# A change to a kernel

A Trainium2 kernel in Tile for eight cores. Each change is traced through the code before it is run; then its result is given, and at the end why.

## The inputs

From the reference program:

~~~python
D_MODEL = 1024
BATCH = 1
SEQ = 1024
DEPTH = 1
HEAD_DIM = 64
HEADS_PER_GROUP = 8
DILATED_GROUPS = ((128, 1), (512, 4), (2048, 16))
N_ATTN_HEADS = HEADS_PER_GROUP * len(DILATED_GROUPS)
ATTN_QKV_WIDTH = N_ATTN_HEADS * HEAD_DIM
ATTN_OUT_WIDTH = HEADS_PER_GROUP * HEAD_DIM
N_FOURIER_GROUPS = 4
FOURIER_GROUP_DIM = 128
FOURIER_WIDTH = N_FOURIER_GROUPS * FOURIER_GROUP_DIM
D_FF = 4 * D_MODEL
NUM_BUCKETS = 32
REL_MAX_DISTANCE = 1024
Q_OFF = 0
K_OFF = Q_OFF + ATTN_QKV_WIDTH
V_OFF = K_OFF + ATTN_QKV_WIDTH
F_OFF = V_OFF + ATTN_QKV_WIDTH
GA_OFF = F_OFF + FOURIER_WIDTH
GF_OFF = GA_OFF + D_MODEL
IN_WIDTH = GF_OFF + D_MODEL
DEEPNORM_ALPHA = (2 * DEPTH) ** 0.25
DEEPNORM_BETA = (8 * DEPTH) ** -0.25
LN_EPS = 1e-5
NEG_INF = -1e30
kernel_name = "hybrid_fourier_dilated_attn_encoder"
_drawn_inputs = setup_float32
def setup_float32(seed: int = 0) -> dict:
    key = jax.random.key(0)
    ks = jax.random.split(key, 16)
    f32 = jnp.float32
    nrm = lambda k, shape, scale: jax.random.normal(k, shape, f32) * scale
    return {
        "x": nrm(ks[0], (BATCH, SEQ, D_MODEL), 1.0),
        "rel_bias": nrm(ks[1], (NUM_BUCKETS, N_ATTN_HEADS), 0.1),
        "w_in": nrm(ks[2], (DEPTH, D_MODEL, IN_WIDTH), D_MODEL ** -0.5),
        "w_fourier_out": nrm(ks[3], (DEPTH, FOURIER_WIDTH, D_MODEL), DEEPNORM_BETA * FOURIER_WIDTH ** -0.5),
        "w_attn_out": nrm(ks[4], (DEPTH, ATTN_OUT_WIDTH, D_MODEL), DEEPNORM_BETA * ATTN_OUT_WIDTH ** -0.5),
        "w_out": nrm(ks[5], (DEPTH, D_MODEL, D_MODEL), DEEPNORM_BETA * D_MODEL ** -0.5),
        "ln1_g": 1.0 + nrm(ks[6], (DEPTH, D_MODEL), 0.02),
        "ln1_b": nrm(ks[7], (DEPTH, D_MODEL), 0.02),
        "w_up": nrm(ks[8], (DEPTH, D_MODEL, D_FF), D_MODEL ** -0.5),
        "b_up": nrm(ks[9], (DEPTH, D_FF), 0.02),
        "w_down": nrm(ks[10], (DEPTH, D_FF, D_MODEL), DEEPNORM_BETA * D_FF ** -0.5),
        "b_down": nrm(ks[11], (DEPTH, D_MODEL), 0.02),
        "ln2_g": 1.0 + nrm(ks[12], (DEPTH, D_MODEL), 0.02),
        "ln2_b": nrm(ks[13], (DEPTH, D_MODEL), 0.02),
    }
def setup_float32(seed=0):
    import zlib
    import numpy as np
    out = dict(_drawn_inputs(seed))
    spreads = {}
    factors = {'rel_bias': 8.0,
     'w_attn_out': 3.436,
     'ln1_b': 2.766,
     'b_up': 4.658,
     'b_down': 3.946,
     'ln2_g': 2.889,
     'ln2_b': 2.747}
    for name, (base, spread) in spreads.items():
        noise = np.random.default_rng([zlib.crc32(name.encode()), seed]).standard_normal(out[name].shape)
        drawn = base * np.exp(spread * noise) if base else spread * noise
        out[name] = __import__('jax').numpy.asarray(drawn.astype(out[name].dtype))
    for name, factor in factors.items():
        out[name] = (out[name] * factor).astype(out[name].dtype)
    return out
def setup_inputs():
    return {k: jnp.asarray(v).astype(jnp.bfloat16) for k, v in setup_float32(0).items()}
~~~

## The kernel

This version passes the check below. Lines that stand in the diff are not repeated here, as marked.

~~~python
import math
import numpy as np
import ml_dtypes
import concourse.bass as bass
from concourse import mybir
from concourse.masks import make_identity
BF = mybir.dt.bfloat16
F32 = mybir.dt.float32
ACT = mybir.ActivationFunctionType
OP = mybir.AluOpType
GROUPS = [list(range(8))]
ALPHA = 2.0 ** 0.25
EPS = 1e-5
NEG = -1e30
W = 384
CORES = ("core_a", "core_b", "hbm")
def input_shard_spec():
    return {
        "w_fourier_out": (None, None, CORES),
        "w_attn_out": (None, None, CORES),
        "w_up": (None, None, CORES),
        "b_up": (None, CORES),
        "w_down": (None, CORES, None),
    }
def _buckets(rel):
    n = np.abs(rel)
    n_f = np.maximum(n, 1).astype(np.float32)
    large = 8 + (np.log(n_f / 8) / math.log(1024 / 8) * 8).astype(np.int32)
    large = np.minimum(large, 15)
    return (np.where(rel > 0, 16, 0) + np.where(n < 8, n, large)).astype(np.int32)
def _bias_onehot():
    oh = np.zeros((33, 6, W), np.float32)
    for g, d in enumerate((1, 4, 16)):
        for rev in range(2):
            i = np.arange(W)
            rel = (192 - i) if rev else (i - 192)
            if g < 2:
                b, ok = _buckets(rel * d), np.abs(rel) <= 64
            else:
                b, ok = _buckets(rel // 2 * d), (rel % 2 == 0) & (np.abs(rel) <= 126)
            oh[b[ok], 2 * g + rev, i[ok]] = 1.0
# ... lines 42 to 55 stand in the diff
    t = np.stack([np.cos(a) / 32, np.sin(a) / 32], 0)
    return t.reshape(1024, 512).astype(ml_dtypes.bfloat16)
def _f32_consts():
    signs = ((1, 1, 1, 1), (1, -1, 1, -1), (1, 1, -1, -1), (1, -1, -1, 1))
    c = np.zeros((4, 128, 128), np.float32)
    for j, sg in enumerate(signs):
        for b in range(4):
            for b2 in range(4):
                for t in range(32):
                    c[j, 32 * b + t, 32 * b2 + t] = sg[b] / 4
    return np.ascontiguousarray(c.transpose(1, 0, 2)).reshape(128, 512)
def _red_onehot():
    c = np.zeros((128, 2, 32), np.float32)
    for s in range(2):
        for p in range(128):
            c[p, s, 16 * s + p % 16] = 1.0
    return c.reshape(128, 64).astype(ml_dtypes.bfloat16)
def _alt():
    r = np.where(np.arange(512) % 2 == 0, 1.0, -1.0) / 32
    return r.reshape(1, 512).astype(ml_dtypes.bfloat16)
def _weave(a, b):
    n, m = len(a), len(b)
    j = 0
    for i, f in enumerate(a):
        f()
        while j < m and (j + 1) * n <= (i + 1) * m:
            b[j]()
            j += 1
# ... lines 84 to 90 stand in the diff
    out = outs[0]
    pid = nc.sync.partition_id()
    oh_d = nc.inline_tensor(_bias_onehot(), name="oh_d")
    cd_d = nc.inline_tensor(_chan_dft(), name="cd_d")
    sd_d = nc.inline_tensor(_seq_dft(), name="sd_d")
# ... lines 96 to 101 stand in the diff
        tc.psum_pool(name="ps", bufs=1) as ps,
        tc.tile_pool(name="dr", bufs=1, space=bass.MemoryType.DRAM) as dr,
        nc.allow_non_contiguous_dma(reason="small strided loads"),
        nc.allow_low_precision(reason="bf16 max"),
    ):
        def mm_tile(dt=F32, n=512):
            return ps.tile([128, n], dt, name="mm", tag="mm", bufs=3)
        def s_tile():
            return ps.tile([128, 512], F32, name="s", tag="s", bufs=3)
        def acc_tile():
# ... lines 112 to 122 stand in the diff
            out=tab[0:32],
            in_=ins["rel_bias"].rearrange("b (g h) -> b g h", h=8)[:, :, bass.ds(pid, 1)].rearrange("b g o -> b (g o)"),
# ... lines 125 to 149 stand in the diff
        K = sb.tile([65, 3, 1024], BF, name="K")
        nc.gpsimd.memset(K[64:65], 1.0)
        mhalf = sb.tile([128, 2], F32, name="mhalf")
        nc.gpsimd.memset(mhalf[:], -0.5)
        svs = [sb.tile([128, 2, 8], F32, name=f"sv{i}") for i in range(6)]
        for sv in svs:
# ... lines 156 to 163 stand in the diff
        nc.sync.dma_start(out=alc[:], in_=al_d[0:1, 0:128].rearrange("o p -> p o"))
        wg = sb.tile([128, 8, 2, 128], BF, name="wg")
        for i in range(2):
            nc.sync.dma_start(out=wg[:, :, i, :], in_=w_in[:, :, 5120 + 1024 * i:6144 + 1024 * i][:, :, bass.ds(pid * 128, 128)])
        sd = sb.tile([128, 2, 4, 512], BF, name="sd", tag="sdd")
# ... lines 169 to 175 stand in the diff
        for h in range(2):
            for c in range(4):
                nc.sync.dma_start(
                    out=xr[32 * c:32 * c + 32, h],
                    in_=ins["x"][0, 512 * h:512 * h + 512, 256 * c:256 * c + 256][bass.ds(pid * 64, 64), :].rearrange("(q t) f -> t q f", q=2))
        gb = sb.tile([128, 5, 256], BF, name="gb")
        for i, nm in enumerate(("ln1_g", "ln1_b", "b_down", "ln2_g", "ln2_b")):
            for c in range(4):
                nc.sync.dma_start(out=gb[32 * c:32 * c + 32, i, :], in_=ins[nm][0:1, 256 * c:256 * c + 256].to_broadcast([32, 256]))
        bu16 = sb.tile([128, 4], BF, name="bu16")
        nc.sync.dma_start(out=bu16[:], in_=ins["b_up"][0].rearrange("(m p) -> p m", p=128))
        fc = sb.tile([128, 512], F32, name="fc")
        nc.sync.dma_start(out=fc[:], in_=fc_d[:, :])
        ro = sb.tile([128, 2, 32], BF, name="ro")
        nc.sync.dma_start(out=ro[:].rearrange("p s t -> p (s t)"), in_=ro_d[:, :])
        wu = sb.tile([128, 8, 512], BF, name="wu")
# ... lines 192 to 231 stand in the diff
                return t[:, 128 * i:128 * i + 128]
            if g == 1:
                s = 512 * (i // 4) + i % 4
                return t[:, s:s + 509:4]
            return t[:, i:i + 1017:8]
        mall = sb.tile([128, 24], F32, name="mall")
        def first_pass(g, i, dst):
            if g == 0:
                lo, hi = max(0, 128 * i - 64), min(1024, 128 * i + 192)
                kk, b0 = K[0:64, 0, lo:hi], lo - (128 * i - 64)
                bias = BT[:, 0, b0:b0 + hi - lo]
                n = hi - lo
            elif g == 1:
                h, r = divmod(i, 4)
                kk = K[0:64, 1, r + 4 * 64 * h:r + 4 * (64 * h + 191) + 1:4]
                bias = BT[:, 2, 64 - 64 * h:256 - 64 * h]
                n = 192
            else:
                kk = toks(K[0:64, 2, :], 2, i)
# ... lines 251 to 264 stand in the diff
            def mm(i, k):
                nc.tensor.matmul(p[:, 64 * i:64 * i + 64], toks(xT[:, k, :], g, i), wv[:, k, g, :], start=k == 0, stop=k == 7, skip_group_check=True)
                if i == 7 and k == 7:
                    nc.scalar.copy(V[:, g, :, 0:64], p[:].rearrange("p (i c) -> p i c", i=8))
            return [lambda i=i, k=k: mm(i, k) for i in range(8) for k in range(8)]
        def run(*lists):
# ... lines 271 to 294 stand in the diff
                nc.tensor.matmul(p[:], wg[:, k, i, :], xT[:, k, 512 * h:512 * h + 512], start=k == 0, stop=k == 7)
# ... lines 296 to 315 stand in the diff
            nc.vector.tensor_tensor(
# ... lines 317 to 330 stand in the diff
            nc.tensor.matmul(pz[:, 256 + 64 * t:320 + 64 * t], uo[:, 128 * t:128 * t + 128], cd[:, 64:128], start=True, stop=True, skip_group_check=True)
        pz1 = sm_tile([1, 64])
        nc.tensor.matmul(pz1[:], u_sb[:, 512:513], cd[:, 0:64], start=True, stop=True)
        zc = sb.tile([128, 4, 64], BF, name="zc")
        zs = sb.tile([128, 4, 64], BF, name="zs")
        zn = sb.tile([128, 4, 64], BF, name="zn")
# ... lines 337 to 345 stand in the diff
            nc.tensor.matmul(pf[0][64:128, :], zc[:, t, :], sd[:, 0, t, :], start=t == 0, stop=False, skip_group_check=True)
            nc.tensor.matmul(pf[1][0:64, :], zc[:, t, :], sd[:, 0, t, :], start=t == 0, stop=False, skip_group_check=True)
        for t in range(4):
            nc.tensor.matmul(pf[0][64:128, :], zn[:, t, :], sd[:, 1, t, :], start=False, stop=False, skip_group_check=True)
            nc.tensor.matmul(pf[1][0:64, :], zs[:, t, :], sd[:, 1, t, :], start=False, stop=False, skip_group_check=True)
        nc.tensor.matmul(pf[0][64:128, :], z1[:], al[:], start=False, stop=True, skip_group_check=True)
        nc.tensor.matmul(pf[1][0:64, :], z1[:], al[:], start=False, stop=True, skip_group_check=True)
        pe = sm_tile([64, 1])
        for t in range(4):
            nc.tensor.matmul(pe[:], zc[:, t, :], alc[:], start=t == 0, stop=False)
        nc.tensor.matmul(pe[:], z1[:], al[:, 0:1], start=False, stop=True)
# ... lines 357 to 362 stand in the diff
                lo, hi = max(512 * h, 128 * j - 64), min(512 * h + 512, 128 * j + 192)
                if lo < hi:
                    b0 = lo - (128 * j - 64)
                    r.append((0, j, hi - lo, BT[:, 1, b0:b0 + hi - lo], (lo, 1)))
            for rr in range(4):
                for kt in range(2):
                    lo, hi = max(128 * h, 128 * kt - 64), min(128 * h + 128, 128 * kt + 192)
                    b0 = lo - (128 * kt - 64)
                    r.append((1, kt * 4 + rr, hi - lo, BT[:, 3, b0:b0 + hi - lo], (rr + 4 * lo, 4)))
            for i in range(8):
                r.append((2, i, 64, BT[:, 5, 64 + 64 * h:128 + 64 * h], (512 * h + i, 8)))
            return r
        def view(t, start, step, n):
            return t[:, start:start + step * (n - 1) + 1:step] if step > 1 else t[:, start:start + n]
        def pack(regs):
            banks, cur, used = [], [], 0
            for r in regs:
                if used + r[2] > 512 or (cur and cur[0][0][0] != r[0]):
                    banks.append((cur, used))
                    cur, used = [], 0
                cur.append((r, used))
# ... lines 384 to 390 stand in the diff
            def scores(bi):
                regs, used = banks[bi]
                st = s_tile()
                for (g, kt, n, bias, (s0, sp)), o in regs:
                    nc.tensor.matmul(st[:, o:o + n], ident[:], bias, start=True, stop=False, skip_group_check=True)
                    nc.tensor.matmul(st[:, o:o + n], toks(K[0:65, g, :], g, kt), view(Q[0:65, g, :], s0, sp, n), start=False, stop=True, skip_group_check=True)
                pt = wk.tile([128, 512], BF, name="pt", tag="pt", bufs=3)
                nc.scalar.activation(pt[:, 0:used], st[:, 0:used], ACT.Exp, scale=0.125)
                pts.append(pt)
            def values(bi):
                regs, used = banks[bi]
                for ri, ((g, kt, n, bias, (s0, sp)), o) in enumerate(regs):
                    nc.tensor.matmul(
                        view(acc[:], s0 - 512 * h, sp, n), V[:, g, kt, :], pts[bi][:, o:o + n],
                        start=bi == 0 and ri == 0, stop=bi == len(banks) - 1 and ri == len(regs) - 1, skip_group_check=True)
            nb = len(banks)
            for b in range(nb + 2):
                if b < nb:
# ... lines 409 to 422 stand in the diff
            for r in range(8):
                nc.tensor.matmul(ya[:], wy[0:64, r, :], big[0:64, r, c], start=r == 0, stop=r == 7)
                nc.tensor.matmul(yf[:], wy[64:128, r, :], big[64:128, r, c], start=r == 0, stop=r == 7)
            m1 = wk.tile([128, 512], BF, name="m1", tag="m1", bufs=1)
            m2 = wk.tile([128, 512], BF, name="m2", tag="m2", bufs=1)
            mg = sb.tile([128, 512], BF, name=f"mg{h}")
            nc.vector.scalar_tensor_tensor(m1[:], tgs[h, 0][:], 1.0, ya[:], OP.add, OP.mult)
# ... lines 430 to 445 stand in the diff
            for q in range(nq):
# ... lines 447 to 455 stand in the diff
            for q in range(nq):
                nc.vector.scalar_tensor_tensor(dst[:, q, :], t[:, q, :], rstd[:, q:q + 1], gb[:, gi + 1, :], OP.mult, OP.add)
        hss = [sb.tile([128, 2, 256], BF, name=f"hs{h}") for h in range(2)]
        hls = [sb.tile([128, 8, 64], BF, name=f"hl{h}") for h in range(2)]
        hbs = [sb.tile([128, 2, 256], F32, name=f"hb{h}") for h in range(2)]
        def out_proj(h):
            po = acc_tile()
            for q in range(2):
                for r in range(8):
                    for c in range(4):
                        nc.tensor.matmul(
                            po[32 * c:32 * c + 32, 256 * q:256 * q + 256], mTs[h][:, r, 32 * q:32 * q + 32], wo[:, r, 256 * c:256 * c + 256],
                            start=r == 0, stop=r == 7, skip_group_check=True)
# ... lines 469 to 476 stand in the diff
                for c in range(2):
                    j = 2 * q + c
                    nc.tensor.transpose(pt[:, j * 128:(j + 1) * 128], hss[h][:, q, c * 128:(c + 1) * 128], ident[:])
            for q in range(2):
                dst = hls[h][:, :, 32 * q:32 * q + 32].rearrange("p (b c) t -> p c b t", c=2)
                src = pt[:, 256 * q:256 * q + 256].rearrange("p (c b t) -> p c b t", c=2, b=4)
                if q:
# ... lines 484 to 517 stand in the diff
        os_ = sb.tile([128, 4, 256], BF, name="os_")
        h1s = [sb.tile([128, 4, 512], BF, name=f"h1{h}", tag="wqh", bufs=2) for h in range(2)]
        def mlp_up(h, m):
            p = mm_tile()
            for k in range(8):
                nc.tensor.matmul(p[:].rearrange("p (r t) -> p r t", r=8), wu[:, k, m * 128:(m + 1) * 128], hTs[h][:, :, k * 64:(k + 1) * 64], start=k == 0, stop=k == 7)
            a = wk.tile([128, 512], BF, name="a", tag="a")
            nc.scalar.activation(a[:].rearrange("p (s r t) -> p r s t", s=4, r=8), p[:].rearrange("p (r s t) -> p r s t", r=8, s=4), ACT.Relu, bias=bu[:, m:m + 1])
            nc.vector.tensor_tensor(h1s[h][:, m, :], a[:], a[:], OP.mult)
        def mlp_down(cc, h, s):
            d = dd[:, s, :]
            for c in range(2):
                p = mm_tile()
                for m in range(4):
                    nc.tensor.matmul(p[:], h1s[h][:, m, 128 * s:128 * s + 128], wd[:, m, 512 * c:512 * c + 512], start=m == 0, stop=m == 3)
                if c:
                    nc.vector.tensor_copy(d[:, 512:1024], p[:])
                else:
                    nc.scalar.copy(d[:, 0:512], p[:])
            i = 4 * h + s
            inc = cc.remote_dma_broadcast_einops(e_all[:, i, :], d, remote_sem=cc.sems[i], rearrange="R (S t) f -> S (R t) f", sizes={"t": 16})
            cc.wait_inc(cc.sems[i], inc, acquire=[e_all[:, i, :]])
        def reduce(pr, h, s):
            for c in range(4):
# ... lines 542 to 583 stand in the diff
~~~

## The check

Each version is built for the chip and then run in the instruction-level simulator with its race detector on. The run must end, and the outputs must be finite and agree with the reference within bounds. A version can fail by a data race, a semaphore race, a deadlock, NaN or inf, wrong values, a read of memory that it has not written, or a refusal by the build. The simulator fills memory that was never written with NaN and refuses most reads of bytes that still belong to an earlier tile. Tile gives a tile its slot at its first write; tiles of one tag take their slots in the order in which the code first writes them, while other ready work may be reordered; a deadlock over slots is found when the kernel is built. The race detector takes semaphore waits and drains, with what follows from them, as order. Queue order serves between TensorE's matmuls and transposes, except in the row-tile case below; on another engine it does not order a compute instruction's write after an earlier compute instruction's read, whatever the distance. It also counts as data races, when nothing orders them, two engines on one PSUM bank and 32-partition quadrant, reads included; two matmuls from different row tiles of one tiling mode into one bank and quadrant; and two Pool instructions in which different Q7 cores both read or both write the same 16 partitions, the cores being counted from each operand's start partition. A wait on an engine's compute instruction covers its earlier compute instructions. Most reads of SBUF or PSUM bytes last written under another tensor's name are refused, padding included.

## Change 1, to the kernel above

~~~diff
--- before.py
+++ after.py
@@ -42,14 +42,18 @@
             oh[32, 2 * g + rev, i[~ok]] = NEG
     return oh.reshape(33, 6 * W).astype(ml_dtypes.bfloat16)
 def _chan_dft():
-    ch = np.arange(128)[:, None]
-    t = np.zeros((8, 128, 128), np.float64)
+    ch = np.arange(64)[:, None]
+    t = np.zeros((8, 64, 128), np.float64)
     for c in range(8):
-        j = 64 * (c % 2) + np.arange(64)[None, :]
+        j = 2 * np.arange(64)[None, :] + c % 2
         a = 2 * np.pi * ((ch * j) % 128) / 128
         t[c, :, 0:64] = np.cos(a) / math.sqrt(128)
         t[c, :, 64:128] = np.sin(a) / math.sqrt(128)
-    return t.reshape(8 * 128, 128).astype(ml_dtypes.bfloat16)
+    return t.reshape(8 * 64, 128).astype(ml_dtypes.bfloat16)
+def _fold_sign():
+    s = np.ones((8, 128), np.float32)
+    s[1::2] = -1.0
+    return s.reshape(1024, 1)
 def _seq_dft():
     s = np.arange(512)
     a = 2 * np.pi * ((s[:, None] * s[None, :]) % 1024) / 1024
@@ -84,7 +88,7 @@
     for f in b[j:]:
         f()
 def kernel(tc, ins, outs):
-    with tc.manual_schedule(engines={mybir.EngineType.PE}):
+    with tc.manual_schedule(engines={mybir.EngineType.PE, mybir.EngineType.Activation, mybir.EngineType.DVE, mybir.EngineType.Pool}):
         _kernel(tc, ins, outs)
 def _kernel(tc, ins, outs):
     nc = tc.nc
@@ -96,6 +100,7 @@
     fc_d = nc.inline_tensor(_f32_consts(), name="fc_d")
     ro_d = nc.inline_tensor(_red_onehot(), name="ro_d")
     al_d = nc.inline_tensor(_alt(), name="al_d")
+    sg_d = nc.inline_tensor(_fold_sign(), name="sg_d")
     with (
         tc.sbuf_pool(name="sb", bufs=1) as sb,
         tc.sbuf_pool(name="wk", bufs=2) as wk,
@@ -112,11 +117,16 @@
             return ps.tile([128, 512], F32, name="acc", tag="acc", bufs=1)
         def sm_tile(shape, dt=F32):
             return ps.tile(shape, dt, name="sm", tag="sm", bufs=1)
-        wz = sb.tile([128, 128], BF, name="wz")
+        wz = sb.tile([128, 512], BF, name="wz")
         nc.vector.memset(wz[:], 0.0)
-        pw = s_tile()
-        for i in range(40):
-            nc.tensor.matmul(pw[:, 0:128], wz[:], wz[:], start=True, stop=True, skip_group_check=True)
+        def warm(n, w):
+            pw = s_tile()
+            for i in range(n):
+                nc.tensor.matmul(pw[:, 0:w], wz[:, 0:128], wz[:, 0:w], start=True, stop=True, skip_group_check=True)
+        warm(24, 128)
+        w_in = ins["w_in"][0].rearrange("(k p) c -> p k c", p=128)
+        xk = sb.tile([128, 8, 128], BF, name="xk")
+        nc.sync.dma_start(out=xk[:], in_=ins["x"][0].rearrange("(t p) d -> p t d", p=128)[:, :, bass.ds(pid * 128, 128)])
         tab = sb.tile([33, 3], BF, name="tab")
         nc.vector.memset(tab[32:33], 1.0)
         nc.sync.dma_start(
@@ -125,25 +135,37 @@
         )
         oh = sb.tile([33, 6 * W], BF, name="oh", tag="early2")
         nc.scalar.dma_start(out=oh[:], in_=oh_d[:, :])
-        x_all = sb.tile([128, 8, 1024], BF, name="x_all", tag="big")
         wq = sb.tile([128, 8, 3, 128], BF, name="wq", tag="wqh", bufs=2)
         wv = sb.tile([128, 8, 3, 64], BF, name="wv", tag="wqh", bufs=2)
-        w_in = ins["w_in"][0].rearrange("(k p) c -> p k c", p=128)
-        xin = ins["x"][0].rearrange("(t p) d -> t p d", p=128)
         def head_cols(sec, g):
             o = 1536 * sec + 512 * g
             return w_in[:, :, o:o + 512][:, :, bass.ds(pid * 64, 64)]
-        for t in range(4):
-            nc.sync.dma_start(out=x_all[:, t, :], in_=xin[t])
         for g in range(3):
             for c in range(2):
                 nc.sync.dma_start(out=wq[:, :, g, 64 * c:64 * c + 64], in_=head_cols(c, g))
-        for t in range(4, 8):
-            nc.sync.dma_start(out=x_all[:, t, :], in_=xin[t])
         for g in range(3):
             nc.sync.dma_start(out=wv[:, :, g, :], in_=head_cols(2, g))
         ident = sb.tile([128, 128], BF, name="ident")
         make_identity(nc, ident[:])
+        xm = sb.tile([128, 1024], BF, name="xm")
+        xT = sb.tile([128, 8, 1024], BF, name="xT", tag="xt")
+        big = sb.tile([128, 8, 1024], BF, name="bigr", tag="big")
+        mTs = [sb.tile([128, 8, 64], BF, name=f"mTall{h}") for h in range(2)]
+        hTs = [sb.tile([128, 8, 512], BF, name=f"hT{h}") for h in range(2)]
+        cm = tc.collective(replica_groups=GROUPS, shared_outs=[xT[:], big[:], mTs[0][:], mTs[1][:], hTs[0][:]], sems=9)
+        cc = cm.__enter__()
+        def send(i, dst, src, cc=cc, **kw):
+            inc = cc.remote_dma_broadcast_einops(dst, src, remote_sem=cc.sems[i], **kw)
+            cc.wait_inc(cc.sems[i], inc, acquire=[dst])
+        ag = dict(repeat="R p f -> S p R f")
+        px = mm_tile(BF, 1024)
+        for t in range(8):
+            nc.tensor.transpose(px[:, t * 128:(t + 1) * 128], xk[:, t, :], ident[:])
+        nc.vector.tensor_copy(xm[:, 0:256], px[:, 0:256])
+        nc.scalar.copy(xm[:, 256:512], px[:, 256:512])
+        nc.vector.tensor_copy(xm[:, 512:1024], px[:, 512:1024])
+        for i, (a, b) in enumerate(((0, 256), (256, 512), (512, 1024))):
+            send(i, xT[:, :, a:b], xm[:, a:b], **ag)
         V = sb.tile([128, 3, 8, 128], BF, name="V")
         nc.gpsimd.memset(V[:, :, :, 64:128], 1.0)
         Q = sb.tile([65, 3, 1024], BF, name="Q")
@@ -156,8 +178,10 @@
             nc.gpsimd.memset(sv[:], math.sqrt(EPS))
         wf = sb.tile([128, 8, 128], BF, name="wf")
         nc.sync.dma_start(out=wf[:], in_=w_in[:, :, 4608:5120][:, :, bass.ds((pid // 2) * 128, 128)])
-        cd = sb.tile([128, 128], BF, name="cd")
-        nc.sync.dma_start(out=cd[:], in_=cd_d[bass.ds(pid * 128, 128), :])
+        sg = sb.tile([128, 1], F32, name="sg")
+        nc.sync.dma_start(out=sg[:], in_=sg_d[bass.ds(pid * 128, 128), :])
+        cd = sb.tile([64, 128], BF, name="cd")
+        nc.sync.dma_start(out=cd[:], in_=cd_d[bass.ds(pid * 64, 64), :])
         al = sb.tile([1, 512], BF, name="al")
         nc.sync.dma_start(out=al[:], in_=al_d[:, :])
         alc = sb.tile([128, 1], BF, name="alc")
@@ -169,7 +193,9 @@
         nc.sync.dma_start(out=sd[:].rearrange("p f t s -> p (f t) s"), in_=sd_d[:, :].rearrange("(f t p) s -> p (f t) s", f=2, p=128))
         wy = sb.tile([128, 8, 128], BF, name="wy")
         nc.sync.dma_start(out=wy[0:64], in_=ins["w_attn_out"][0].rearrange("(r e) c -> e r c", e=64))
-        nc.sync.dma_start(out=wy[64:128], in_=ins["w_fourier_out"][0].rearrange("(r e) c -> e r c", e=64))
+        for i in range(2):
+            nc.sync.dma_start(
+                out=wy[64:128, i:8:2, :], in_=ins["w_fourier_out"][0].rearrange("(g m p) c -> m p g c", g=4, p=2)[:, i])
         wo = sb.tile([128, 8, 1024], BF, name="wo")
         nc.sync.dma_start(out=wo[:], in_=ins["w_out"][0].rearrange("(k p) c -> p k c", p=128))
         xr = sb.tile([128, 2, 2, 256], BF, name="xr")
@@ -192,40 +218,31 @@
         nc.sync.dma_start(out=wu[:], in_=ins["w_up"][0].rearrange("(k p) c -> p k c", p=128))
         wd = sb.tile([128, 4, 1024], BF, name="wd")
         nc.sync.dma_start(out=wd[:], in_=ins["w_down"][0].rearrange("(k p) c -> p k c", p=128))
-        bu = sb.tile([128, 4], F32, name="bu")
-        nc.gpsimd.tensor_copy(bu[:], bu16[:])
-        xa = sb.tile([128, 2, 512], F32, name="xa")
-        nc.gpsimd.tensor_scalar(xa[:], xr[:].rearrange("p h q f -> p h (q f)"), ALPHA, 0.0, OP.mult, OP.add)
         tabr = sb.tile([33, 3, 128], BF, name="tabr")
         nc.vector.tensor_copy(tabr[:], tab[:].unsqueeze(2).to_broadcast([33, 3, 128]))
         vsb = sb.tile([128, 6, W], BF, name="vsb", tag="early")
         for i in range(6):
             p = mm_tile()
             nc.tensor.matmul(p[:, 0:W], tabr[:, i // 2, :], oh[:, i * W:(i + 1) * W], start=True, stop=True)
-            nc.scalar.activation(vsb[:, i, :], p[:, 0:W], ACT.Copy, scale=8.0)
+            if i % 2:
+                nc.scalar.activation(vsb[:, i, :], p[:, 0:W], ACT.Copy, scale=8.0)
+            else:
+                nc.vector.tensor_scalar(vsb[:, i, :], p[:, 0:W], 8.0, None, OP.mult)
         vdr = dr.tile([6, 128 * W], BF, name="vdr")
         nc.scalar.dma_start(out=vdr[:].rearrange("v (p w) -> p v w", p=128), in_=vsb[:])
         toe = vdr[:, 128:128 + 128 * (W - 1)].rearrange("v (p w) -> p v w", w=W - 1)
         BT = sb.tile([128, 6, 256], BF, name="BT")
         nc.gpsimd.dma_start(out=BT[:], in_=toe[:, :, 0:256])
-        xT = sb.tile([128, 8, 1024], BF, name="xT", tag="xt")
-        def transpose_x(t):
-            p = mm_tile(BF, 1024)
-            for k in range(8):
-                nc.tensor.transpose(p[:, k * 128:(k + 1) * 128], x_all[:, t, k * 128:(k + 1) * 128], ident[:])
-            dst = xT[:, :, t * 128:(t + 1) * 128]
-            src = p[:].rearrange("p (k c) -> p k c", k=8)
-            if t % 2 == 0:
-                nc.vector.tensor_copy(dst, src)
-            else:
-                nc.scalar.copy(dst, src)
+        warm(4, 512)
+        def evac_qk(n, g, p):
+            nc.scalar.copy(Q[0:64, g, n * 512:(n + 1) * 512], p[0:64, :])
+            nc.vector.tensor_copy(K[0:64, g, n * 512:(n + 1) * 512], p[64:128, :])
         def proj_qk(n, g):
             p = mm_tile()
             def mm(k):
                 nc.tensor.matmul(p[:], wq[:, k, g, :], xT[:, k, n * 512:(n + 1) * 512], start=k == 0, stop=k == 7)
                 if k == 7:
-                    nc.scalar.copy(Q[0:64, g, n * 512:(n + 1) * 512], p[0:64, :])
-                    nc.vector.tensor_copy(K[0:64, g, n * 512:(n + 1) * 512], p[64:128, :])
+                    evac_qk(n, g, p)
             return [lambda k=k: mm(k) for k in range(8)]
         def toks(t, g, i):
             if g == 0:
@@ -251,14 +268,18 @@
                 bias = BT[:, 4, 64:192]
                 n = 128
             nc.tensor.matmul(dst[:, 0:n], toks(Q[0:64, g, :], g, i), kk, start=True, stop=True, skip_group_check=True)
-            junk = wk.tile([128, 256], BF, name="junk", tag="junk")
             c = g * 8 + i
-            nc.vector.tensor_tensor_reduce(junk[:, 0:n], dst[:, 0:n], bias, 1.0, NEG, OP.add, OP.max, mall[:, c:c + 1])
+            def reduce():
+                junk = wk.tile([128, 256], BF, name="junk", tag="junk")
+                nc.vector.tensor_tensor_reduce(junk[:, 0:n], dst[:, 0:n], bias, 1.0, NEG, OP.add, OP.max, mall[:, c:c + 1])
+            return reduce
         def first_pass_pairs(g):
             def pair(i):
                 st = s_tile()
-                first_pass(g, i, st[:, 0:256])
-                first_pass(g, i + 1, st[:, 256:512])
+                r0 = first_pass(g, i, st[:, 0:256])
+                r1 = first_pass(g, i + 1, st[:, 256:512])
+                r0()
+                r1()
             return [lambda i=i: pair(i) for i in range(0, 8, 2)]
         def proj_v(g):
             p = mm_tile()
@@ -271,24 +292,21 @@
             for l in lists:
                 for f in l:
                     f()
-        for t in range(4):
-            transpose_x(t)
-        run(proj_qk(0, 0), proj_qk(0, 1), proj_qk(0, 2))
-        for t in range(4, 8):
-            transpose_x(t)
+        pq = [mm_tile() for g in range(3)]
+        for i in range(2):
+            for g in range(3):
+                for k in range(8):
+                    nc.tensor.matmul(pq[g][:, 256 * i:256 * i + 256], wq[:, k, g, :], xT[:, k, 256 * i:256 * i + 256], start=k == 0, stop=k == 7, skip_group_check=True)
+                if i:
+                    evac_qk(0, g, pq[g])
+        fp0, fp1, fp2 = (first_pass_pairs(g) for g in range(3))
         run(proj_qk(1, 0))
-        fp0, fp1, fp2 = (first_pass_pairs(g) for g in range(3))
-        _weave(proj_qk(1, 1), fp0[0:3])
-        _weave(proj_qk(1, 2), fp0[3:4] + fp1[0:2])
+        _weave(proj_qk(1, 1), fp0[0:1])
+        _weave(proj_qk(1, 2), fp0[1:2])
         v0, v1, v2 = proj_v(0), proj_v(1), proj_v(2)
-        _weave(v0, fp1[2:4])
-        _weave(v1 + v2, fp2)
-        u_sb = sb.tile([128, 1024], BF, name="u_sb")
-        def proj_u(n):
-            p = mm_tile()
-            for k in range(8):
-                nc.tensor.matmul(p[:], wf[:, k, :], xT[:, k, n * 512:(n + 1) * 512], start=k == 0, stop=k == 7)
-            nc.scalar.copy(u_sb[:, n * 512:(n + 1) * 512], p[:])
+        _weave(v0 + v1 + v2, fp0[2:] + fp1 + fp2)
+        w64 = sb.tile([128, 8, 64], BF, name="w64")
+        u_sb = sb.tile([64, 1024], BF, name="u_sb")
         def gate(h, i):
             p = mm_tile()
             for k in range(8):
@@ -296,20 +314,33 @@
             tg = sb.tile([128, 512], BF, name=f"tg{h}{i}")
             nc.scalar.activation(tg[:], p[:], ACT.Tanh, scale=0.5)
             return tg
-        proj_u(0)
         mneg = sb.tile([128, 24], BF, name="mneg")
         nc.vector.tensor_scalar(mneg[:], mall[:], -1.0, None, OP.mult)
+        nc.vector.scalar_tensor_tensor(w64[:], wf[:, :, 64:128], sg[:, 0:1], wf[:, :, 0:64], OP.mult, OP.add)
         pm = sm_tile([24, 128], BF)
         nc.tensor.transpose(pm[:], mneg[:], ident[:])
         mT = sb.tile([24, 128], BF, name="mT")
         nc.vector.tensor_copy(mT[:], pm[:])
         mrow = sb.tile([65, 24, 128], BF, name="mrow", tag="early")
         nc.scalar.dma_start(out=mrow[64:65], in_=mT[:])
+        nc.scalar.preload_act_table_set("natural_log_exp_and_others")
+        pu = mm_tile()
+        for k in range(8):
+            for n in range(2):
+                nc.tensor.matmul(pu[64 * n:64 * n + 64, :], w64[:, k, :], xT[:, k, n * 512:(n + 1) * 512], start=k == 0, stop=k == 7, skip_group_check=True)
+        nc.scalar.copy(u_sb[:, 0:512], pu[0:64, :])
+        nc.vector.tensor_copy(u_sb[:, 512:1024], pu[64:128, :])
+        ue = sb.tile([64, 512], BF, name="ue")
+        uo = sb.tile([64, 512], BF, name="uo")
+        nc.gpsimd.memset(uo[:, 0:1], 0.0)
+        nc.gpsimd.tensor_copy(ue[:, 0:1], u_sb[:, 0:1])
+        nc.vector.tensor_tensor(ue[:, 1:512], u_sb[:, 1:512], u_sb[:, 1023:512:-1], OP.add)
+        nc.vector.tensor_tensor(uo[:, 1:512], u_sb[:, 1:512], u_sb[:, 1023:512:-1], OP.subtract)
         mr0 = mrow[64:65, 0:8, :].rearrange("o a b -> o (a b)")
         mr1 = mrow[64:65, 8:16, :].rearrange("o (h r) p -> o h p r", h=2)
         mr2 = mrow[64:65, 16:24, :].rearrange("o r n -> o n r")
         mt = sb.tile([65, 1024], BF, name="mt", tag="early2")
-        for h in range(2):
+        def union_max(h):
             sl = slice(512 * h, 512 * h + 512)
             nc.vector.tensor_tensor(
                 mt[64:65, sl].rearrange("o (p r) -> o p r", r=4), mr0[:, sl].rearrange("o (p r) -> o p r", r=4), mr1[:, h], OP.min)
@@ -317,14 +348,7 @@
                 Q[64:65, 0, sl].rearrange("o (n r) -> o n r", r=8), mt[64:65, sl].rearrange("o (n r) -> o n r", r=8), mr2[:, 64 * h:64 * h + 64, :], OP.min)
             nc.scalar.copy(Q[64:65, 1, sl], Q[64:65, 0, sl])
             nc.vector.tensor_copy(Q[64:65, 2, sl], Q[64:65, 0, sl])
-        proj_u(1)
-        ue = sb.tile([128, 512], BF, name="ue")
-        uo = sb.tile([128, 512], BF, name="uo")
-        nc.gpsimd.memset(uo[:, 0:1], 0.0)
-        nc.gpsimd.tensor_copy(ue[:, 0:1], u_sb[:, 0:1])
-        nc.vector.tensor_tensor(ue[:, 1:512], u_sb[:, 1:512], u_sb[:, 1023:512:-1], OP.add)
-        nc.vector.tensor_tensor(uo[:, 1:512], u_sb[:, 1:512], u_sb[:, 1023:512:-1], OP.subtract)
-        tgs = {(0, 0): gate(0, 0)}
+        tgs = {}
         pz = mm_tile()
         for t in range(4):
             nc.tensor.matmul(pz[:, 64 * t:64 * t + 64], ue[:, 128 * t:128 * t + 128], cd[:, 0:64], start=True, stop=True, skip_group_check=True)
@@ -337,9 +361,9 @@
         z1 = sb.tile([1, 64], BF, name="z1")
         nc.scalar.copy(zc[:].rearrange("p t j -> p (t j)"), pz[:, 0:256])
         nc.vector.tensor_scalar(zn[:].rearrange("p t j -> p (t j)"), pz[:, 256:512], -1.0, None, OP.mult)
+        nc.vector.tensor_copy(z1[:], pz1[:])
         nc.scalar.copy(zs[:].rearrange("p t j -> p (t j)"), pz[:, 256:512])
-        nc.vector.tensor_copy(z1[:], pz1[:])
-        tgs[0, 1] = gate(0, 1)
+        union_max(0)
         aF = sb.tile([128, 1024], BF, name="aF")
         pf = [s_tile(), s_tile()]
         for t in range(4):
@@ -357,6 +381,8 @@
         nc.scalar.copy(aF[64:128, 0:512], pf[0][64:128, :])
         nc.vector.tensor_copy(aF[64:128, 513:1024], pf[1][0:64, 511:0:-1])
         nc.vector.tensor_copy(aF[64:128, 512:513], pe[:])
+        send(3, big[64:128], aF[64:128, :], **ag)
+        union_max(1)
         def regions(h):
             r = []
             for j in range(8):
@@ -384,7 +410,8 @@
                 used += r[2]
             banks.append((cur, used))
             return banks
-        def second_pass(h):
+        def second_pass(h, hooks={}):
+            nc.scalar.preload_act_table_set("natural_log_exp_and_others")
             acc = acc_tile()
             banks = pack(regions(h))
             pts = []
@@ -409,14 +436,12 @@
                     scores(b)
                 if b >= 2:
                     values(b - 2)
-            nc.scalar.preload_act_table_set("natural_log_exp_and_others")
+                if b in hooks:
+                    hooks[b]()
             rec = wk.tile([64, 512], F32, name="rec", tag="rec", bufs=1)
             nc.scalar.activation(rec[:], acc[64:128, :], ACT.Ln)
             nc.scalar.activation(rec[:], rec[:], ACT.Exp, scale=-1.0)
             nc.vector.tensor_tensor(aF[0:64, 512 * h:512 * h + 512], acc[0:64, :], rec[:], OP.mult)
-        big = sb.tile([128, 8, 1024], BF, name="bigr", tag="big")
-        mTs = [sb.tile([128, 8, 64], BF, name=f"mTall{h}") for h in range(2)]
-        hTs = [sb.tile([128, 8, 512], BF, name=f"hT{h}") for h in range(2)]
         def merge(h):
             ya, yf = mm_tile(), mm_tile()
             c = slice(512 * h, 512 * h + 512)
@@ -430,16 +455,21 @@
             nc.vector.scalar_tensor_tensor(m2[:], tgs[h, 1][:], 1.0, yf[:], OP.add, OP.mult)
             nc.vector.tensor_tensor(mg[:], m1[:], m2[:], OP.add)
             return mg
-        def ln_stats(r, nq, sv):
+        def ln_a(r, nq):
             st6 = wk.tile([128, 2, 6], F32, name="st6", tag="st6")
             mv = wk.tile([128, 2, 2], F32, name="mv", tag="mv")
             for q in range(nq):
                 nc.vector.bn_stats(st6[:, q, :], r[:, q, :])
+            for q in range(nq):
                 nc.vector.bn_aggr(mv[:, q, :], st6[:, q, :])
+            return mv
+        def ln_b(mv, nq):
             pst = sm_tile([128, 2, 8])
             nc.tensor.matmul(pst[:, 0:nq, 0:2], fc[:, 0:128], mv[:, 0:nq, :], start=True, stop=True, skip_group_check=True)
             for j in range(3):
                 nc.tensor.matmul(pst[:, 0:nq, 2 + j], fc[:, 128 * (j + 1):128 * (j + 2)], mv[:, 0:nq, 0], start=True, stop=True, skip_group_check=True)
+            return pst
+        def ln_c(r, nq, gi, dst, sv, pst):
             nc.vector.tensor_copy(sv[:, 0:nq, 0:5], pst[:, 0:nq, 0:5])
             vv = wk.tile([128, 2], F32, name="vv", tag="vv")
             jk = wk.tile([128, 4], F32, name="jk", tag="jk")
@@ -447,9 +477,6 @@
                 nc.vector.tensor_tensor_reduce(jk[:], sv[:, q, 2:6], sv[:, q, 2:6], 1.0, sv[:, q, 1:2], OP.mult, OP.add, vv[:, q:q + 1])
             rstd = wk.tile([128, 2], F32, name="rstd", tag="rstd")
             nc.gpsimd.tensor_tensor(rstd[:, 0:nq], vv[:, 0:nq], mhalf[:, 0:nq], OP.pow)
-            return rstd
-        def ln_apply(r, nq, gi, dst, sv):
-            rstd = ln_stats(r, nq, sv)
             t = wk.tile([128, 2, 256], F32, name="lnt", tag="lnt", bufs=1)
             for q in range(nq):
                 nc.vector.scalar_tensor_tensor(t[:, q, :], r[:, q, :], sv[:, q, 0:1], gb[:, gi, :], OP.subtract, OP.mult)
@@ -469,8 +496,6 @@
             r1 = wk.tile([128, 2, 256], F32, name="r1", tag="r1")
             nc.vector.scalar_tensor_tensor(r1[:].rearrange("p q f -> p (q f)"), po[:], 0.5, xa[:, h, :], OP.mult, OP.add)
             return r1
-        def ln1(h, r1):
-            ln_apply(r1, 2, 0, hss[h], svs[h])
         def ln1_t(h):
             pt = mm_tile(BF, 512)
             for q in range(2):
@@ -484,34 +509,32 @@
                     nc.scalar.copy(dst, src)
                 else:
                     nc.vector.tensor_copy(dst, src)
+        def residual2(h):
             for q in range(2):
                 nc.vector.scalar_tensor_tensor(hbs[h][:, q, :], hss[h][:, q, :], ALPHA, gb[:, 2, :], OP.mult, OP.add)
+        a2a = dict(rearrange="R p S t -> S p R t")
         second_pass(0)
-        with tc.collective(
-            replica_groups=GROUPS, shared_outs=[big[:], mTs[0][:], mTs[1][:], hTs[0][:], hTs[1][:]], sems=7
-        ) as cc:
-            def send(i, dst, src, **kw):
-                inc = cc.remote_dma_broadcast_einops(dst, src, remote_sem=cc.sems[i], **kw)
-                cc.wait_inc(cc.sems[i], inc, acquire=[dst])
-            ag = dict(repeat="R p f -> S p R f")
-            send(0, big[64:128], aF[64:128, :], **ag)
-            send(1, big[0:64, :, 0:512], aF[0:64, 0:512], **ag)
-            second_pass(1)
-            send(2, big[0:64, :, 512:1024], aF[0:64, 512:1024], **ag)
-            mg = merge(0)
-            send(3, mTs[0][:], mg[:].rearrange("p (s t) -> p s t", s=8), rearrange="R p S t -> S p R t")
-            tgs[1, 0] = gate(1, 0)
-            tgs[1, 1] = gate(1, 1)
-            r1 = out_proj(0)
-            ln1(0, r1)
-            mg = merge(1)
-            send(4, mTs[1][:], mg[:].rearrange("p (s t) -> p s t", s=8), rearrange="R p S t -> S p R t")
+        send(4, big[0:64, :, 0:512], aF[0:64, 0:512], **ag)
+        bu = sb.tile([128, 4], F32, name="bu")
+        nc.gpsimd.tensor_copy(bu[:], bu16[:])
+        xa = sb.tile([128, 2, 512], F32, name="xa")
+        nc.gpsimd.tensor_scalar(xa[:], xr[:].rearrange("p h q f -> p h (q f)"), ALPHA, 0.0, OP.mult, OP.add)
+        tgs[0, 0] = gate(0, 0)
+        tgs[0, 1] = gate(0, 1)
+        mg = merge(0)
+        send(5, mTs[0][:], mg[:].rearrange("p (s t) -> p s t", s=8), **a2a)
+        tgs[1, 0] = gate(1, 0)
+        r1 = out_proj(0)
+        mv = ln_a(r1, 2)
+        tgs[1, 1] = gate(1, 1)
+        pst = ln_b(mv, 2)
+        ln_c(r1, 2, 0, hss[0], svs[0], pst)
+        def half0_h():
             ln1_t(0)
-            send(5, hTs[0][:], hls[0][:].rearrange("p b t -> p (b t)"), **ag)
-            r1 = out_proj(1)
-            ln1(1, r1)
-            ln1_t(1)
-            send(6, hTs[1][:], hls[1][:].rearrange("p b t -> p (b t)"), **ag)
+            send(6, hTs[0][:], hls[0][:].rearrange("p b t -> p (b t)"), **ag)
+        second_pass(1, {4: half0_h})
+        send(7, big[0:64, :, 512:1024], aF[0:64, 512:1024], **ag)
+        residual2(0)
         e_all = sb.tile([128, 8, 1024], BF, name="e_all", tag="xt")
         oa = sb.tile([128, 4, 8, 256], BF, name="oa", tag="big")
         dd = sb.tile([128, 4, 1024], BF, name="dd", tag="sdd")
@@ -542,42 +565,65 @@
                 nc.tensor.matmul(
                     pr[32 * c:32 * c + 32, 0:256], ro[:, s % 2, :], e_all[:, 4 * h + s, 256 * c:256 * c + 256],
                     start=s % 2 == 0, stop=s % 2 == 1, skip_group_check=True)
-        def finish(cc, h, q, pr):
-            i = 2 * h + q
+        def fin_a(h, q, pr):
             r2 = wk.tile([128, 1, 256], F32, name="r2", tag="r2")
             nc.vector.tensor_tensor(r2[:, 0, :], pr[:, 0:256], hbs[h][:, q, :], OP.add)
-            ln_apply(r2, 1, 3, os_[:, i:i + 1, :], svs[2 + i])
-            inc = cc.remote_dma_broadcast_einops(oa[:, i], os_[:, i, :], remote_sem=cc.sems[8 + i], repeat="R p f -> S p R f")
-            cc.wait_inc(cc.sems[8 + i], inc, acquire=[oa[:, i]])
+            return r2, ln_a(r2, 1)
+        def fin_c(cc, h, q, r2, pst):
+            i = 2 * h + q
+            ln_c(r2, 1, 3, os_[:, i:i + 1, :], svs[2 + i], pst)
+            send(8 + i, oa[:, i], os_[:, i, :], cc=cc, **ag)
             for c in range(4):
                 o = out[0, 512 * h:512 * h + 512, 256 * c:256 * c + 256].rearrange("(r q t) f -> q t r f", r=8, q=2)
-                (nc.sync if c % 2 else nc.scalar).dma_start(out=o[q], in_=oa[32 * c:32 * c + 32, i])
-        with tc.collective(replica_groups=GROUPS, shared_outs=[e_all[:], oa[:]], sems=12, stream="mlp") as cc:
-            for m in range(4):
-                mlp_up(0, m)
-            for s in range(4):
-                mlp_down(cc, 0, s)
-            mlp_up(1, 0)
+                (nc.scalar if c % 2 and i == 3 else nc.sync).dma_start(out=o[q], in_=oa[32 * c:32 * c + 32, i])
+        mlp_up(0, 0)
+        mg = merge(1)
+        send(8, mTs[1][:], mg[:].rearrange("p (s t) -> p s t", s=8), **a2a)
+        cm.__exit__(None, None, None)
+        mlp_up(0, 1)
+        mlp_up(0, 2)
+        r1 = out_proj(1)
+        mv = ln_a(r1, 2)
+        mlp_up(0, 3)
+        pst = ln_b(mv, 2)
+        ln_c(r1, 2, 0, hss[1], svs[1], pst)
+        with tc.collective(replica_groups=GROUPS, shared_outs=[e_all[:], oa[:], hTs[1][:]], sems=13, stream="mlp") as cc:
+            mlp_down(cc, 0, 0)
+            mlp_down(cc, 0, 1)
+            ln1_t(1)
+            send(12, hTs[1][:], hls[1][:].rearrange("p b t -> p (b t)"), cc=cc, **ag)
+            residual2(1)
+            mlp_down(cc, 0, 2)
             pr = s_tile()
             reduce(pr, 0, 0)
             reduce(pr, 0, 1)
-            mlp_up(1, 1)
-            finish(cc, 0, 0, pr)
+            r2, mv = fin_a(0, 0, pr)
+            mlp_down(cc, 0, 3)
+            pst = ln_b(mv, 1)
+            fin_c(cc, 0, 0, r2, pst)
+            mlp_up(1, 0)
             pr = s_tile()
             reduce(pr, 0, 2)
             reduce(pr, 0, 3)
+            r2, mv = fin_a(0, 1, pr)
+            mlp_up(1, 1)
+            pst = ln_b(mv, 1)
+            fin_c(cc, 0, 1, r2, pst)
             mlp_up(1, 2)
-            finish(cc, 0, 1, pr)
             mlp_up(1, 3)
             mlp_down(cc, 1, 0)
             mlp_down(cc, 1, 1)
             mlp_down(cc, 1, 2)
             pr = s_tile()
             reduce(pr, 1, 0)
+            reduce(pr, 1, 1)
             mlp_down(cc, 1, 3)
-            reduce(pr, 1, 1)
-            pr2 = s_tile()
-            reduce(pr2, 1, 2)
-            finish(cc, 1, 0, pr)
-            reduce(pr2, 1, 3)
-            finish(cc, 1, 1, pr2)
+            r2, mv = fin_a(1, 0, pr)
+            pst = ln_b(mv, 1)
+            fin_c(cc, 1, 0, r2, pst)
+            pr = s_tile()
+            reduce(pr, 1, 2)
+            reduce(pr, 1, 3)
+            r2, mv = fin_a(1, 1, pr)
+            pst = ln_b(mv, 1)
+            fin_c(cc, 1, 1, r2, pst)
~~~

### Trace

1. Hunks in order.
- `_chan_dft` becomes (8,64,128) with `j = 2*m + c%2`; `_fold_sign` is new.
- `manual_schedule` now names PE, Activation, DVE and Pool. `sg_d` is a new inline tensor.
- `wz` widens to 512; `warm` uses tag "s"; `xk` replaces `x_all`.
- `xm`, `px` (tag "mm"), and an early collective with 9 semaphores sharing `xT`, `big`, both `mTs` and `hTs[0]`; three sends gather `xT`.
- `sg` [128,1], `cd` [64,128], and `wy[64:128, i:8:2]`.
- `vsb` is evacuated by ACT and DVE; `evac_qk`; `first_pass` returns its reduce; `pq` is three "mm" tiles.
- `w64`, `pu` and `u_sb` [64,1024] are new forms; `union_max` becomes a function.
- Send 3 moves up; `second_pass` gains hooks; layer norm is split into `ln_a`, `ln_b`, `ln_c`.
- The tail is reordered; the second collective has 13 semaphores and shares `hTs[1]`.

2. Does the folded transform keep its value? For channel ch+64 the angle grows by pi*j, so cos and sin gain (-1)^j. Core c has j of parity c%2. `s[1::2] = -1.0` on an (8,128) array gives rows 128c..128c+127 the sign of odd c, and `sg_d[bass.ds(pid * 128, 128), :]` takes exactly those. `w64` = wf[64:128]*sg + wf[0:64]. The sign is right on cores 0, 1 and 7.

3. Output weights: core r holds group r//2 (`(pid // 2) * 128`) and frequencies 2m + r%2. The source `"(g m p) c -> m p g c"` at p=i yields row 128g+2m+i, and lands in `wy[64+m, 2g+i]`. `merge` reads `wy[64:128, r]` with r = 2g+i. For r=3, m=5 this is row 128+11, frequency 11 of group 1. The permutation agrees.

4. Shapes after the fold. `pu[64*n:64*n+64]` gets lhsT [128,64] and 512 columns, one bank. The groups n=0 and n=1 interleave, each with its own `start`. Does one start clear the other's bits? The Trainium skill's PSUM page puts the cleared region at the bank times the quadrants written: quadrants 0,1 against 2,3, so no. Both have K=128, hence no pair of different row tiles. `pz` uses ue[:,128t..] [64,128] with cd [64,64], K=64 on both; `pz1` uses [64,1] with [64,64]. `ue[:,0:1]` and `uo[:,0:1]` are written on Pool, and 1:512 on DVE. Every byte read has a writer.

5. The x gather. `xk[p,t,d]` is token 128t+p, feature 128*pid+d; eight transposes fill px columns 128t, 2048 bytes, one bank. `xm` is filled 0:256, 256:512, 512:1024. `"R p f -> S p R f"` puts core R at `xT[:, R, a:b]`, and k=R matches `(k p)` in `w_in`. `pq` at i=0 reads columns 0:256 (send 0), i=1 reads 256:512 (send 1), and `proj_qk(1, *)` reads 512:1024 (send 2). ACT and DVE both read px's bank; Tile orders any same-bank pair of two engines within a tensor, so no conflict remains.

6. `pq[g]`: the start at i=1 clears the whole bank's bits. Does this lose columns 0:256? That group finished at k=7 and only bits are cleared, not data. The evacuation comes after i=1 and reads the whole 512 columns. The sum survives.

7. Semaphores. First collective: 0,1,2 for `xT`; 3 for `big[64:128]`; 4 and 7 for `big[0:64]` halves; 5 `mTs[0]`; 6 `hTs[0]`; 8 `mTs[1]`: nine, each used once. Second: `cc.sems[4h+s]` 0..7, `8 + i` 8..11, and 12: thirteen, each once. The default `cc=cc` binds the first collective; calls in the second pass `cc=cc` explicitly. No increment can serve another wait.

8. Could the ordered queues deadlock? The first-write order against readers, by tag:
- "mm" (3): px is drained before the vsb tiles; the three `pq` tiles are drained by `evac_qk` before `proj_qk(1,0)` writes; merge holds two.
- "s" (3): `pf` holds two; scores hold one at a time.
- "sm" (1): pm is copied to mT, pz1 to z1 before `pe`, pe before pst; each pst is read by `ln_c` before the next `ln_b`.
- "acc" (1): second_pass(0), out_proj(0), second_pass(1), out_proj(1), each drained by its reads before the next.
- "pt" (3): values run two banks behind.
- "mv" and "r2" (2): at most one is pending at a time.
- "xt": e_all follows the last `xT` reader, gate(1,1). "big": oa follows merge(1). "wqh": h1s[0] follows the projections.

All readers precede the next first write in the code, so queues in code order cannot cycle. Every core sends before its matching wait, in one order. What `cm.__exit__` emits is not printed; it comes after merge(1) and send 8, with all nine waits already written.

9. The hook: regions(1) for group 0 have widths 64,192,256,256,192, giving two banks; group 1 totals 768, two banks; group 2 is 512, one bank. nb=5, so b runs 0..6 and `{4: half0_h}` fires. `ln1_t(0)` reads hss[0], finished by the earlier `ln_c`. mlp_up(0,0) then reads an acquired `hTs[0]`, with `bu` written after second_pass(0).

10. First passes: fp0[0] runs after proj_qk(1,0), so K group 0 is whole; fp1 and fp2 run after proj_qk(1,2). The weave of 192 items with 10 fires all ten, so all 24 columns of `mall` exist before `mneg`. `union_max(0)` and `(1)` both precede second_pass(0), which reads Q[64:65].

11. Space is near the limit, so it is added in bytes.
- xt, big and wqh: 45056.
- Through early and ident, 57120; xk and xm, 61216; mTs and hTs, 79648.
- V, Q and K, 98080; through wf, 100544; through wg and sd, 114176.
- wy and wo, 132608; through ro, 139424; wu and wd, 155808; through mall, 159744.
- w64, u_sb and tg, 166912; through aF, 172992; mg, hs, hl and hb, 183232; bu, xa and os_, 189408.
- wk: 18816.

The sum is 208224 against about 208 KiB, leaving about 4,600. Tiles in unseen lines are not counted, but the growth over the passing version is about 6 KiB and is all printed.

12. Tail: `reduce(pr,0,0)` and `(0,1)` follow their mlp_downs; `reduce(1,2)` and `(1,3)` follow mlp_down(1,3). send 12 precedes mlp_up(1,0), the first reader of hTs[1]. residual2(0) and (1) precede fin_a(0,*) and fin_a(1,*). svs[5] is the last index of six. Column 5 of sv keeps its preset sqrt(EPS), since `ln_c` copies only 0:5.

13. Operands: `sg` is fp32 [128,1], loaded by DMA; the even `vsb` tiles use `tensor_scalar` from PSUM on DVE with one PSUM input; Pool touches only SBUF. The tanh gates after the preload get their own table load, since the skill's ScalarE page says the back end puts a load before each activation that needs one.

14. Weighing: no fault was found. The riskiest new access is the early remote write into `xT`, closed by `cc.wait_inc(cc.sems[i], inc, acquire=[dst])` on the column ranges that the projections read. Residual risks are the space margin and the unseen behaviour of the collective's exit. The forecast is a pass.

Verdict before the run: it passes the check (chance of passing: 80 in 100).

### Result

The version passed the check.

## Why change 1 passed

A near version read memory that it had not written, or went out of bounds:

~~~text
concourse.bass_interp.WorkerFailure: Worker process crashed during simulation: 1 (exit code 1), 2 (exit code 1), 3 (exit code 1), 4 (exit code 1), 5 (exit code 1), 6 (exit code 1), 7 (exit code 1), 8 (exit code 1)
Worker 1 raised RuntimeError: Attempt to read data for sbuf tensor hT0_164 (id: 18) accessed memory that's uninitialized
(The other workers' errors are in this exception's `raised`, and on stderr.)
~~~

From that version to this one:

~~~diff
--- before.py
+++ after.py
@@ -533,5 +533,5 @@
             ln1_t(0)
             send(6, hTs[0][:], hls[0][:].rearrange("p b t -> p (b t)"), **ag)
-        second_pass(1, {7: half0_h})
+        second_pass(1, {4: half0_h})
         send(7, big[0:64, :, 512:1024], aF[0:64, 512:1024], **ag)
         residual2(0)
~~~

`half0_h` is the only printed code that fills `hTs[0]`: `ln1_t(0)` builds `hls[0]`, and `send(6, hTs[0][:], ...)` pushes it to all cores. `second_pass` calls it only through `if b in hooks:` inside `for b in range(nb + 2)`, so the key must be a value that `b` takes.

For h=1, `regions` gives group 0 widths 64, 192, 256, 256, 192, which `pack` puts in banks of 512 and 448. Group 1 alternates 64 and 128 four times, giving 448 and 320. Group 2 is eight times 64, one bank of 512. So nb is 5 and b runs 0 to 6. Key 4 fires once.

The near version's key 7 equals nb + 2, one past the last trip. The hook is silently skipped, send 6 is never issued, and `mlp_up(0, 0)` reads `hTs[0]` regardless. Its message, a read of `hT0_164` that is uninitialized, names that tensor; the reading instruction is not named but is likely a matmul of `mlp_up`. The deciding rule comes from the code (the trip count) and the check (unwritten memory is refused).

With key 4, `acquire=[dst]` makes those later reads wait for semaphore 6's count, while `wait_inc` itself holds no engine.

On a chip. No chip run of this version is shown, and a pass in the simulator leaves that open.

The trace in hindsight. The forecast was right. Step 9 decided it: nb=5, "b runs 0..6 and `{4: half0_h}` fires", which recounts exactly and is the very line the near version breaks. It also noted that `mlp_up(0, 0)` reads an acquired `hTs[0]`. The byte sum of step 11 recounts to 208224, leaving about 4,600. Its reserve about tiles in unseen lines is idle, since every line marked as left out stands in the diff. Step 8 rested on unseen behaviour of `cm.__exit__`; the pass settles that for the build and simulator. Step 14 ranked the write into `xT` as riskiest, while the near run shows the hook key was the closer edge.

To carry over. When work that fills a buffer is moved into a hook keyed by a loop index, compute the loop's trip count from the packed banks and confirm that the key is reached before the buffer's first reader.
